# A change to a kernel

A Trainium2 kernel in raw Bass. Each change is traced through the code before it is run; then its result is given, and at the end why.

## The inputs

From the reference program:

~~~python
D_MODEL = 1024
BATCH = 1
SEQ = 512
DEPTH = 1
HEAD_DIM = 64
MIX_WIDTH = D_MODEL
N_GROUPS = 4
GROUP_WIDTH = MIX_WIDTH // N_GROUPS
HEADS_PER_GROUP = GROUP_WIDTH // HEAD_DIM
FOX_HEADS = HEADS_PER_GROUP
MOBA_HEADS = HEADS_PER_GROUP
SB_HEADS = HEADS_PER_GROUP
SWA_HEADS = HEADS_PER_GROUP
SWA_KV_HEADS = SWA_HEADS // 2
SWA_KV_WIDTH = SWA_KV_HEADS * HEAD_DIM
QUERY_BLOCK = 128
MOBA_BLOCK = 256
MOBA_TOPK = 3
MOBA_QUERY_CHUNK = 32
SWA_WINDOW = 128
NUM_BUCKETS = 32
REL_MAX_DISTANCE = 1024
RMS_EPS = 1e-6
FORGET_BIAS_INIT = 2.0
NEG_INF = -1e30
ATTN_SCALE = HEAD_DIM ** -0.5
SPLIT_SIZES = (
    GROUP_WIDTH, GROUP_WIDTH, GROUP_WIDTH, FOX_HEADS, GROUP_WIDTH,
    GROUP_WIDTH, GROUP_WIDTH, GROUP_WIDTH, GROUP_WIDTH,
    GROUP_WIDTH, GROUP_WIDTH, GROUP_WIDTH, GROUP_WIDTH,
    GROUP_WIDTH, SWA_KV_WIDTH, SWA_KV_WIDTH, GROUP_WIDTH,
)
IN_WIDTH = sum(SPLIT_SIZES)
N_NSA_HEADS = 8
N_KV_HEADS = 2
GQA_GROUP = N_NSA_HEADS // N_KV_HEADS
N_BRANCHES = 3
def setup_inputs(seed=0):
    out = dict(first_inputs(seed))
    for name, value in second_inputs(seed + 1).items():
        if name != "x":
            out[name + "_2"] = value
    return out
def setup_inputs(seed=0):
    import zlib
    import numpy as np
    out = dict(_drawn_inputs(seed))
    spreads = {}
    factors = {'norm_gain': 5.256,
     'b_forget': 5.201,
     'fox_qk_gain': 8.0,
     'moba_qk_gain': 8.0,
     'swa_qk_gain': 8.0,
     'sinks': 64.0,
     'rel_bias': 6.99,
     'cmp_pos_k_2': 64.0,
     'gmlp_ln_b_2': 200.0,
     'rel_bias_2': 39.853,
     'norm_mix_pre_2': 8.0,
     'norm_mix_post_2': 21.85,
     'norm_ffn_pre_2': 8.0,
     'norm_ffn_post_2': 25.487,
     'cmp_w1_k_2': 8.0,
     'cmp_w2_k_2': 8.0,
     'cmp_pos_v_2': 8.0,
     'cmp_w1_v_2': 7.229,
     'cmp_w2_v_2': 4.146,
     'gmlp_ln_g_2': 64.0,
     'gmlp_b_s_2': 53.232}
    for name, (base, spread) in spreads.items():
        noise = np.random.default_rng([zlib.crc32(name.encode()), seed]).standard_normal(out[name].shape)
        drawn = base * np.exp(spread * noise) if base else spread * noise
        out[name] = jnp.asarray(drawn.astype(out[name].dtype))
    for name, factor in factors.items():
        out[name] = (out[name] * factor).astype(out[name].dtype)
    return out
~~~

## The kernel

This version passes the check below. Parts that the changes do not touch are left out, as marked.

~~~python
from contextlib import ExitStack
import numpy as np
import concourse.bass as bass
from concourse import mybir
F32 = mybir.dt.float32
F32R = mybir.dt.float32r
BF16 = mybir.dt.bfloat16
ALU = mybir.AluOpType
ACT = mybir.ActivationFunctionType
AX = mybir.AxisListType
P = 128
SEQ = 512
D = 1024
NT = SEQ // P
KD = D // P
HD = 64
EPS = 1e-6
LN_EPS = 1e-5
MASK = -1e30
FLOOR = -1e29
QSCALE = HD ** -0.5
FF = 2816
NCMP = 31
RING = 6
SPINS = (3, 5, 3)
X_ORDER = (0, 2, 1, 3)
FQ, FV, FG = 0, 512, 772
MQ, MV, MG = 1028, 1540, 1796
SQ_, SV, SG_ = 2052, 2564, 2820
WQ, WG = 3076, 3588
CHUNKS1 = [
    [(FQ, 512)],
    [(FV, 260)],
    [(MQ, 512)],
    [(MV, 256), (SV, 256)],
    [(SQ_, 512)],
    [(WQ, 512)],
    [(FG, 256), (MG, 256)],
    [(SG_, 256), (WG, 256)],
]
CHUNKS2 = [[(512, 384), (1280, 24)], [(0, 512)], [(896, 384)], [(1816, 512)], [(1304, 512)]]
W_OUT = [[(0, 512)], [(512, 512)]]
GU_CHUNKS = FF // 256
PLAIN = 2
OPS = ("A11", "S1", "S2", "S3", "A12", "A22", "S4")
UNITS = (0, 1, 2, 3, 0, 4, 1)
OP_SLOTS = 4
LO_BY_DVE = (1, 3)
N_OPS = len(OPS) * (GU_CHUNKS - PLAIN)
DOWN_TILES = FF // P
HALVES = {"out2": (1, 0)}
BY_ROWS = {("out2", 1): 3, ("down", DOWN_TILES - 1): 2}
TOKEN_AT = (0, 1, 3, 2)
TOKEN_IN = (0, 1, 2, 0)
FULL = [[(3, 0, 4)], [(2, 0, 3), (0, 0, 1)], [(1, 0, 2)]]
BAND = [[(1, 0, 2), (2, 1, 2)], [(3, 2, 2), (0, 0, 1)]]
KEYS = [[0], [1, 3], [2]]
KEY_COLS = {0: 0, 1: 512, 3: 896, 2: 1024}
def rel_bucket_of(dist, max_distance):
    half = 16
    d = np.maximum(dist, 0)
    ratio = np.log(np.maximum(d, half).astype(np.float32) / np.float32(half)).astype(np.float32)
    large = half + (ratio / np.float32(np.log(max_distance / half)) * np.float32(half)).astype(np.int32)
    return np.where(d < half, d, np.minimum(large, 31))
def one_hot(dist, valid, max_distance):
    out = np.zeros((33, len(dist)), np.float32)
    b = rel_bucket_of(dist, max_distance)
    out[b[valid], np.nonzero(valid)[0]] = 1.0
    out[32, ~valid] = MASK
    return out
def constants():
    i = np.arange(P)
    tri = (i[:, None] <= i[None, :]).astype(np.float32)
    d_full = 511 - np.arange(640)
    d_band = 255 - np.arange(384)
    b, j = np.divmod(np.arange(1024), 64)
    d_cmp = 16 * (29 - j) + b + 1
    return {
        "ident": np.eye(P, dtype=np.float32),
        "tri_ones": np.concatenate([tri, np.ones((P, 384), np.float32)], 1),
        "suffix": np.ascontiguousarray(tri.T),
        "causal": np.where(i[None, :] > i[:, None], np.float32(-MASK), np.float32(0)),
        "strict": np.where(i[:, None] >= i[None, :], np.float32(MASK), np.float32(0)),
        "hot_full": one_hot(d_full, d_full >= 0, 1024),
        "hot_band": one_hot(d_band, (d_band >= 0) & (d_band < 128), 1024),
        "hot_t5": one_hot(d_full, d_full >= 0, 128),
        "hot_cmp": one_hot(d_cmp, d_cmp >= 0, 128),
    }
def slots_and_groups():
    groups, first = [], {}
    s = 0
    for phase, chunks in (("in1", CHUNKS1), ("out1", W_OUT), ("in2", CHUNKS2), ("out2", W_OUT)):
# ... lines 93 to 110 left out
def halves(phase):
    return HALVES.get(phase, (0, 1))
def k_tile(phase, n):
    return 4 * halves(phase)[n // 4] + n % 4
HEAD_COUNT = {"fox": 4, "moba": 4, "swa": 4, "slc": 8, "win": 8}
# ... lines 116 to 196 left out
LAGGED = {("S", "qt"): 0, ("T", "S"): 1, ("O", "T"): 2, ("qt", "qb"): 3, ("F", "sp_b"): 4, ("OS", "F"): 5, ("CS", "cmpkv"): 6,
# ... lines 198 to 201 left out
PLAN = {'lags': (3, 2, 3, 0, 3, 2, 0, 3, 2, 0, 1, 0, 2, 5, 0, 8, 0, 4, 3, 1, 0, 0, 2, 0, 1, 0, 1), 'norm_fox': (42, 11, 7, 5), 'logf': 63, 'C': (84, 4), 'fox': (83, 8, 3, 7, 10), 'norm_moba': (104, 8, 3, 21), 'moba': (130, 7, 6, 4, 11), 'qt_sb': (162, 3), 'sb': (174, 11, 3, 8, 12, 18, 3, 29), 'norm_swa': (196, 6, 4, 11), 'swa': (232, 5, 1, 5, 10), 'gates1': (234, 260), 'gx_out1': (237, -13), 'xt_out1': (256, 0), 'out1': (69,), 'qt_cmp': (41, 4), 'gates2': 38, 'blocks': 55, 'hidden': (64, 65, 67, 69), 'hid_t': (67, 72), 'cmpkv': 70, 'qt_q': (63, 2), 'qt_slc': (67, 4), 'qt_win': (105, 6), 'cmp': (77, 3, 3, 5, 6), 'slc': (88, 6, 2, 6, 10), 'win': (136, 6, 2, 6, 10), 'gelu': (135, 158), 'gm_a': (138, 4), 'gm_b': (146, 5), 'gm_w': (144, 13), 'gm': (162, 6), 'xt_out2': (182, 1), 'out2': (46, 43, 51, 45), 'pow_fox': (0, 1, 0, 0), 'pow_moba': (0, 0, 0, 0), 'pow_swa': (0, 2, 0, 2)}
def make_timeline(first, n_slots):
    tl = []
    def hi_lo(s):
        if s + 4 < n_slots and (s + 4 < first["down", 0] or s >= first["down", 0]):
            tl.append(("split", s + 4))
    def mm(phase, c, n, per=1):
        for j in range(per):
            hi_lo(first[phase, c] + n * per + j)
        tl.append(("mm", phase, c, n))
    def quarter(phase, c, n, t):
        if t == 0:
            mm(phase, c, n)
        else:
            tl.append(("mq", phase, c, n, t))
# ... lines 217 to 222 left out
    before, held, given = {}, [], {}
    def order(step):
        return 0.5 if step[:2] == ("qt", "cmp") else rank[step[0]]
    def on(q, *steps):
        before.setdefault(q, []).extend(steps)
    def softmax_head(q, name, h, plan, pace, lag_t, lag_o):
        for g in range(len(plan)):
            on(q + pace * g, ("S", name, h, g))
            on(q + pace * g + lag_t, ("T", name, h, g))
            on(q + pace * g + lag_o, ("O", name, h, g))
    def heads(name, plan, start, period, pace, lag_t, lag_o):
        for h in range(HEAD_COUNT[name]):
            softmax_head(start + period * h, name, h, plan, pace, lag_t, lag_o)
    for name in ("fox", "moba", "swa"):
        start, step, lag_b, lag_q = PLAN["norm_" + name]
# ... lines 238 to 262 left out
    def flush(q, product=None):
        def ready(step):
            for other in follows(step):
                if other not in given:
                    return False
                pair = (step[0], other[0])
                if pair in LAGGED and q < given[other] + PLAN["lags"][LAGGED[pair]]:
                    return False
            return True
        held.extend(sorted(before.pop(q, []), key=order))
        moved = True
        while moved:
# ... lines 275 to 299 left out
    def out_product(phase, after, begun):
        hf = halves(phase)[1]
        for c in range(2):
            for n in range(KD):
                if c == 0 and n == begun and after:
                    tl.extend(("gx", phase, t, hf) for t in range(2))
                if (phase, c) == ("out2", 1) and n >= 4:
                    tl.extend([("mm", phase, c, n)] if n < KD - 1 else [])
                    if n == 4:
                        tl.extend(("split", first["gu", 0] + j) for j in range(3))
                elif c or n >= begun:
                    mm(phase, c, n)
# ... lines 312 to 318 left out
                if c == 1 and after:
                    if n == 3:
                        tl.extend(("gx", after, t, 0) for t in range(NT))
                    for t in {4: (0,), 5: (1, 2), 6: (3,)}.get(n, ()):
                        tl.append(("xt", after, t, 0))
            if phase == "out1" or c == 0:
                tl.append(("ev", phase, c))
            if phase == "out2" and c == 0:
                tl.append(("gains",))
                tl.extend(("sqa", t) for t in range(NT))
    tl.extend([("zero", "fox"), ("spin", 0), ("gain_cols",), ("spin", 1)])
    tl.extend(("xp", "in1", t, 0) for t in X_ORDER)
    tl.extend([("spin", 2), ("split", 0), ("xt", "in1", 0, 0), ("xt", "in1", 1, 0), ("split", 1)])
    tl.extend([("xt", "in1", 2, 0), ("xt", "in1", 3, 0), ("split", 2), ("split", 3)])
    for c in range(len(CHUNKS1)):
        for k in range(KD):
            for t in range(NT):
                flush(4 * (8 * c + k) + t, ("in1", c, k))
            if (c, k) == (0, 2):
                tl.extend(("xp", "in1", t, 1) for t in X_ORDER)
                tl.extend(("xt", "in1", q, 1) for q in range(4))
            if (c, k) == (0, 3):
                tl.extend(("sq", "in1", t) for t in range(NT))
                tl.append(("ms", "in1", 0))
            if (c, k) == (0, 4):
                tl.append(("hots",))
            if (c, k) == (0, 6):
                tl.extend([("rows",), ("rows_out",)])
            if (c, k) == (0, 7):
                tl.append(("zero", "moba"))
            if (c, k) == (1, 2):
                tl.extend([("cmp_rows",), ("cmp_rows_out",)])
    rest(256, "out1", PLAN["out1"])
    out_product("out1", "in2", len(PLAN["out1"]))
# ... lines 353 to 363 left out
    start, step, lag_t, lag_b, lag_o = PLAN["cmp"]
# ... lines 365 to 374 left out
        start, step = PLAN[name]
# ... lines 376 to 379 left out
    for c in range(len(CHUNKS2)):
        for k in range(KD):
            if c == 0 and k == 0:
                tl.extend([("gx", "in2", 0, 1), ("gx", "in2", 1, 1)])
            for t in range(NT):
                flush(4 * (8 * c + k) + t, ("in2", c, k))
            if c == 0 and k < 3:
                for t in ((0,), (1,), (2, 3))[k]:
                    tl.append(("xt", "in2", t, 1))
                    if t < 2:
                        tl.append(("gx", "in2", t + 2, 1))
                if k == 2:
                    for t in range(NT):
                        tl.append(("sq", "in2", t))
                    tl.append(("ms", "in2", 0))
    rest(160, "out2", PLAN["out2"])
    out_product("out2", None, len(PLAN["out2"]))
    def finish(t):
        return [("sq", "mix", t), ("ms", "mix", t), ("yg", t)]
    row = [("mm", "out2", 1, KD - 1)] + [("mq", "out2", 1, KD - 1, t) for t in range(1, NT)]
    tl.extend([row[0]] + finish(0))
    tl.extend([row[1], ("gx", "gu", 0, 0)] + finish(1) + [("ycopy", 0)])
    tl.extend([row[2], ("gx", "gu", 1, 0)] + finish(2) + [("xt", "gu", 0, 0), ("xt", "gu", 1, 0), ("ycopy", 1)])
    tl.extend([row[3], ("gx", "gu", 2, 0)] + finish(3) + [("ycopy", 2), ("gx", "gu", 3, 0)])
    tl.extend([("mh", "gu", 0, 0, 0), ("xt", "gu", 2, 0), ("ycopy", 3)])
    tl.extend([("mh", "gu", 0, 1, 0), ("xt", "gu", 3, 0), ("split", first["gu", 0] + 3), ("mh", "gu", 0, 2, 0)])
    tl.append(("gx", "gu", 0, 1))
    for n in range(3):
        hi_lo(first["gu", 0] + n)
        tl.append(("mh", "gu", 0, n, 1))
        for t in ((0,), (1,), (2, 3))[n]:
            if t + 1 < NT:
                tl.append(("gx", "gu", t + 1, 1))
            tl.append(("xt", "gu", t, 1))
    def forms(n):
        if n < N_OPS and OPS[n % 7][0] == "S":
            tl.append(("form", n))
    for c in range(PLAIN):
        for k in range(0 if c else 3, KD):
            mm("gu", c, k)
            if c == 0 and 2 < k < 7:
                tl.extend([("res", k - 3), ("sq", "gu", k - 3)])
            if c == 0 and k == 6:
                tl.append(("ms", "gu"))
            if c == 0 and k == 7:
                tl.extend([("token", 0), ("token", 1)])
            if c == 1 and k < 2:
                tl.append(("token", 2 + k))
            if c == 1 and k == 3:
                tl.append(("ev", "gu", 0))
                forms(1)
                tl.append(("operand", 0))
            if c == 1 and k == 5:
                forms(2)
                tl.append(("operand", 1))
            if c == 1 and k == 6:
                forms(3)
                tl.append(("operand", 2))
        if c:
            tl.append(("ev", "gu", c))
    for n in range(N_OPS):
        c, q = PLAIN + n // 7, n % 7
        forms(n + 4)
        if n + 3 < N_OPS:
            tl.append(("operand", n + 3))
        tl.append(("seventh", n))
        if q == 0 and c > PLAIN:
            tl.append(("second", c - 1))
        if q == 1:
            if c > PLAIN:
                tl.append(("ev", "gu", c - 1))
            tl.append(("keep", c))
        if q == 3:
            tl.append(("sum2", c))
        if q == 4:
            tl.append(("sum3", c))
        if q == 5:
            tl.append(("first", c))
        if q == 6:
            tl.append(("first_act", c))
        if n >= N_OPS - 4:
            tl.append(("act", n - (N_OPS - 4)))
        if n == N_OPS - 1:
            tl.extend(("split", first["down", 0] + j) for j in range(4))
    tl.extend([("second", GU_CHUNKS - 1), ("ev", "gu", GU_CHUNKS - 1)])
    for kt in range(DOWN_TILES):
        if 4 <= kt + 2 < DOWN_TILES:
            tl.append(("act", kt + 2))
        mm("down", kt, 0, 2)
    for t in range(NT):
        tl.extend([("sq", "ffn", t), ("yf", t, 0), ("ms", "ffn", t), ("yf", t, 1), ("post", "ffn", t)])
    tl.insert(tl.index(("qa", "swa", 0)), ("zero", "swa"))
    return tl
def hybrid_two_block_kernel(nc, a, c, out):
    groups, first, n_slots = slots_and_groups()
    timeline = make_timeline(first, n_slots)
    nth, seen = {}, {}
    def kind(step):
        k = step[0]
        if k == "hidden" and step[2]:
            return "hidden_b"
        return {"S": "sc", "Z": "sc", "C": "sc", "CS": "sc", "hidden": "sc", "gm": "sc", "cmpkv": "sc",
                "T": "tr", "F": "tr", "CT": "tr", "hid_t": "tr", "qt": "tr", "gm_w": "tr",
                "OS": "o", "O": "o", "CO": "o", "qa": "ms", "gm_a": "ms"}.get(k, k)
    for step in timeline:
# ... lines 485 to 487 left out
    with ExitStack() as ctx:
        def sem(name):
            return ctx.enter_context(nc.semaphore(name))
        BASE = 16512
        raw_half = [n_part if phase != "down" else chunk % 2 for phase, chunk, n_part, _, _ in groups]
        def at(name, kb, shape, dtype=F32):
            return nc.alloc_sbuf_tensor_at(name, [P] + shape, dtype, offset=BASE + int(kb * 1024))
        XT = at("XT", 0, [KD, 2, SEQ], F32R)
        WR = at("WR", 32, [RING, 2, 512], F32R)
        RAW = at("RAW", 56, [2, 4, 512])
# ... lines 498 to 508 left out
        ONES_AT = 117.75 + 456 / 256
        V_AT = int((139 - ONES_AT) * 256)
# ... lines 511 to 562 left out
        GG = at("GG", 159, [D])
        XG = at("XG", 175, [NT, D])
        YG = at("YG", 191, [NT, D])
# ... lines 566 to 569 left out
        TT = at("TT", 168, [4, 4, 2, 256], F32R)
        AT = TT.rearrange("p i k x n -> p (i k x n)").rearrange("p (j x n) -> p j x n", j=8, x=2)
        RAW_B = at("RAW_B", 72, [2, 4, 512])
        formed = [at("formed0", 200, [4, 256]), at("formed1", 104, [4, 256]), at("formed2", 108, [4, 256])]
        gain_ffn = at("gain_ffn", 113.75, [D])
        half = st[:, 0:4]
# ... lines 576 to 604 left out
        psum = ctx.enter_context(nc.psum_tensor("psum", [P, 8, 512], F32))
        MM = [psum[:, i, :] for i in range(4)]
        SC = [psum[:, 4, :], psum[:, 5, :]]
        TR = psum[:, 6, :]
        OB = psum[:, 7, :]
        XB = [psum[:, 4 + i, :] for i in range(4)]
        SET = [[psum[:, i, :] for i in (4, 5, 0, 1)], [psum[:, i, :] for i in (6, 7, 2, 3)]]
        def unit_bank(c, u):
            return (5 * (c - PLAIN) + u) % 8
        last_units = [unit_bank(GU_CHUNKS - 1, u) for u in range(5)]
        others = [b for b in range(8) if b not in last_units]
        DOWN_BANKS = [[last_units[u] for u in (3, 0, 4, 1)], others + [last_units[2]]]
        DOWN = [[psum[:, b, :] for b in row] for row in DOWN_BANKS]
        def raw_block(c, name):
            raw = RAW_B if (c - PLAIN) % 2 == 0 else RAW
            return raw[:, int(name[2]) - 1, :, 256 * (int(name[1]) - 1):256 * int(name[1])]
        WS = WR.rearrange("p s x n -> p (s x n)").rearrange("p (q k x n) -> p q k x n", q=3, k=4, x=2)
        def operand(n):
            q = (n + 1) % OP_SLOTS
            return XT[:, 0:4, :, 256:512] if q == 3 else WS[:, q, :, :, :]
        def token_block(q):
            if q in (0, 4, 6):
                lo = 0 if q == 0 else 4
                return XT[:, lo:lo + 4, :, 256 if q == 6 else 0:512 if q == 6 else 256]
            return TT[:, {1: 0, 2: 1, 3: 2, 5: 3}[q], :, :, :]
        form_index = {n: sum(OPS[m % 7][0] == "S" for m in range(n)) for n in range(N_OPS)}
        lo_index = {n: sum(((m % 7) in LO_BY_DVE) == ((n % 7) in LO_BY_DVE) for m in range(n)) for n in range(N_OPS)}
        def source(n):
            c, name = PLAIN + n // 7, OPS[n % 7]
            return raw_block(c, name) if name[0] == "A" else formed[form_index[n] % 3][:, :, :]
        def wait_lo(eng, n):
            eng.wait_ge(lo_dve if (n % 7) in LO_BY_DVE else lo_pool, lo_index[n] + 1)
        def wait_raw_used(eng, c):
            eng.wait_ge(formed_done, form_index[7 * (c - PLAIN) + 6] + 1)
            for q in (0, 4, 5):
                wait_lo(eng, 7 * (c - PLAIN) + q)
        rows_d = nc.dram_tensor("rows_scratch", [20, 640], F32, kind="Internal").ap()
        rep_d = nc.dram_tensor("rep_scratch", [20, P, 640], F32, kind="Internal").ap()
        cmp_d = nc.dram_tensor("cmp_scratch", [8, 8, 1025], F32, kind="Internal").ap()
        r_d = nc.dram_tensor("r_scratch", [1, SEQ], F32, kind="Internal").ap()
        repb_d = nc.dram_tensor("repb_scratch", [4, P, 384], F32, kind="Internal").ap()
# ... lines 646 to 666 left out
        v_chain = sem("dve_chain")
# ... lines 668 to 730 left out
        formed_done = sem("weight_sums_formed")
        token_done = sem("token_sums_formed")
        token_hi = sem("token_sums_hi")
        token_lo = sem("token_sums_lo")
# ... lines 735 to 740 left out
        def group_cols(phase, chunk):
            return {"in1": CHUNKS1, "out1": W_OUT, "in2": CHUNKS2, "out2": W_OUT}[phase][chunk]
        weights = {"in1": a["w_in"], "out1": a["w_out"], "in2": a["w_in_2"], "out2": a["w_out_2"],
                   "gu": a["w_gate_up_2"], "down": a["w_down_2"]}
        def evac_engine(phase, chunk, t):
            if phase == "out1":
                return "dve"
            return "act" if t % 2 == 0 else "dve"
        ev_count = {}
        n_act = n_dve = 0
        for step in timeline:
# ... lines 752 to 761 left out
        def wait_evacuated(eng, step, t=NT - 1):
            later = [evac_engine(step[1], step[2], u) for u in range(t + 1, NT)]
            for who, count, done in (("act", ev_act, ev_count[step][0]), ("dve", ev_dve, ev_count[step][1])):
                if done - later.count(who) > 0:
                    eng.wait_ge(count, done - later.count(who))
        HEADS = {"fox": (FULL, 4), "moba": (FULL, 4), "swa": (BAND, 4), "slc": (FULL, 8), "win": (FULL, 8)}
        def prev_head(name, h):
            if h:
                return (name, h - 1)
            return {"fox": None, "moba": ("fox", 3), "swa": ("sb", 3), "slc": ("cmp", 3), "win": ("slc", 7)}[name]
        def last_o(head):
            name, h = head
            if name == "sb":
                return ("OS", h)
            if name == "cmp":
                return ("CO", h)
            return ("O", name, h, len(HEADS[name][0]) - 1)
        def head_index(name, h):
            return {"fox": 0, "moba": 4, "swa": 12, "slc": 0, "win": 8}[name] + h
        def segments(plan, g):
            col = 0
            n = sum(len(x) for x in plan[:g])
            for i, j, m in plan[g]:
                yield i, j, m, col, n
                col += m * P
                n += 1
        def width(plan, g):
            return P * sum(m for _, _, m in plan[g])
        GROUP_AT = [0, 512, 1024]
        KINDS1 = {"fox": 0, "moba": 1, "sb": 2, "swa": 3}
        def q_of(name, h):
            if name in KINDS1:
                return QK1[name][:, h, :]
            return qS[:, h, :]
        def k_of(name, h, x=0):
            if name in KINDS1:
                return QK1[name][:, 4 + h // 2, :]
            return kS[0 if name == "slc" else 1][:, x, h // 4, :]
        def v_of(name, h, j):
            if name in ("slc", "win"):
                return V2[:, j, 0 if name == "slc" else 1, :], h // 4
            if name == "swa":
                return V1[:, j, 768:896], h // 2
            lo = 256 * KINDS1[name] + P * (h // 2)
            return V1[:, j, lo:lo + P], h % 2
        def ones_and_v(name, h, j):
            words = V_AT
            if name in ("slc", "win"):
                at_ = words + 2 * P * j + (0 if name == "slc" else P) + HD * (h // 4)
            elif name == "swa":
                at_ = words + 896 * j + 768 + HD * (h // 2)
            else:
                at_ = words + 896 * j + 256 * KINDS1[name] + HD * h
            return ones_up[:, 0:2 * at_].rearrange("p (x n) -> p x n", x=2)[:, :, 0:HD]
        def bias_of(name, h, i, m):
            if name == "fox":
                return fox_c[:, h, 0:m * P]
            if name == "moba":
                return bias_moba[:, h, 384 - P * i:512]
            if name == "swa":
                return bias_swa[:, h, 256 - m * P:256]
            return bias_t5[:, h, 384 - P * i:512]
        def q_ready(name):
            return {"slc": ("qt", "q", 3), "win": ("qt", "win", 3)}.get(name, ("qt", name, 3))
        high_index = {}
        for step in timeline:
# ... lines 828 to 830 left out
        for step in timeline:
# ... lines 832 to 835 left out
            def copy(o, i):
                if phase == "out2":
                    return eng.activation(o, i, ACT.Copy) if act_ else eng.tensor_copy(o, i)
                r = rr[:, t:t + 1]
                return eng.activation(o, i, ACT.Copy, scale=r) if act_ else eng.tensor_scalar(o, i, r, None, ALU.mult)
# ... lines 841 to 879 left out
        def wait_bank(eng, phase, ch, t):
            if t < NT - 1:
                eng.wait_ge(bank_full, (NT - 1) * chunk_ends.index(("mm", phase, ch, KD - 1)) + t + 1)
            else:
                eng.wait_ge(w_used, first[phase, ch] + KD)
        def by_dve(step):
            return step[3] == 0
        def take_transposed(eng, step):
            _, name, h, g = step
            w = width(HEADS[name][0], g)
            eng.wait_ge(tr_in, nth[step] + 1)
            prev = prev_head(name, h)
            if prev is not None:
                same = prev[0] in HEADS and HEADS[prev[0]][0] is HEADS[name][0]
                eng.wait_ge(o_in, nth[("O", *prev, g) if same else last_o(prev)] + 1)
            dst, src = probT[:, GROUP_AT[g]:GROUP_AT[g] + w], TR[:, 0:w]
            (eng.activation(dst, src, ACT.Copy) if eng is nc.scalar else eng.tensor_copy(dst, src)).then_inc(tr_out, 1)
        def xt_bank(step):
            _, phase, t, hf = step
            if (phase, hf) in (("out1", 0), ("out2", 1)):
                return ("mm", t)
            return ("xb", 2 + t % 2 if phase == "gu" else t % 2 if phase == "in2" else t)
        xt_before, by_bank = {}, {}
        for step in timeline:
# ... lines 904 to 906 left out
        def wait_rows(eng, phase, hf, count):
            eng.wait_ge(count, nth["xt", phase, 3, hf] + 1)
        o_heads = {}
        n_heads = 0
        for step in timeline:
# ... lines 912 to 917 left out
        def _(sp):
            def bcast(dst, src, n):
                return sp.dma_start(dst, src.rearrange("o n -> o n").broadcast_to([P, n]))
            x_v = a["x"].rearrange("o (t p) d -> p (o t) d", p=P)
            raw_count = [0, 0]
            def load_group(g):
# ... lines 924 to 942 left out
                W = weights[phase]
# ... lines 944 to 961 left out
            def load_tables():
                sp.dma_start(tab1[0:32, :], a["rel_bias"]).then_inc(s_tab, 16)
                sp.dma_start(tab2[0:32, :], a["rel_bias_2"]).then_inc(s_tab, 16)
                for name, lo, n in (("hot_full", 0, 640), ("hot_band", 640, 384), ("hot_t5", 1024, 640)):
                    sp.dma_start(hots[0:33, lo:lo + n], c[name]).then_inc(s_tab, 16)
            def small_loads():
                sp.dma_start(tri_raw[:, 0:512], c["tri_ones"]).then_inc(s_const, 16)
                sp.dma_start(tri_raw[:, 512:640], c["suffix"]).then_inc(s_const, 16)
                sp.dma_start(stage[:, 0:128], c["causal"]).then_inc(s_const, 16)
                sp.dma_start(stage[:, 128:256], c["strict"]).then_inc(s_const, 16)
                with nc.allow_non_contiguous_dma(reason="gains as columns: a few hundred words, once"):
                    for n, name in enumerate(("fox_qk_gain", "moba_qk_gain", "swa_qk_gain")):
                        for e in range(2):
                            sp.dma_start(qk_gain[64 * e:64 * e + 64, 2 * n:2 * n + 2],
                                         a[name].rearrange("o j d -> d (o j)")).then_inc(s_const, 16)
                bcast(b_forget, a["b_forget"], 4).then_inc(s_const, 16)
                bcast(minus_sinks, a["sinks"], 4).then_inc(s_const, 16)
            def store_rows():
                sp.wait_ge(tab_out, 4)
                sp.dma_start(rows_d[0:4, 0:640], rows[0:4, 0:640]).then_inc(s_rows, 16)
                sp.dma_start(rows_d[4:8, 0:384], rows[4:8, 640:1024]).then_inc(s_rows, 16)
                sp.dma_start(rows_d[8:16, 0:640], rows[0:8, 1024:1664]).then_inc(s_rows, 16)
            def replicate_full(lo):
                for h in range(lo, lo + 4):
                    sp.dma_start(rep_d[h], rows_d[h:h + 1, :].broadcast_to([P, 640])).then_inc(s_rep, 16)
            def replicate_moba():
                sp.wait_ge(s_rows, 48)
                replicate_full(0)
            def replicate_band():
                for h in range(4):
                    sp.dma_start(repb_d[h], rows_d[4 + h:5 + h, 0:384].broadcast_to([P, 384])).then_inc(s_rep, 16)
            def skewed(dst, rep, h, n, pitch):
                return sp.dma_start(dst, bass.AP(rep.tensor, h * P * pitch + P - 1, [[pitch - 1, P], [1, n]]))
            def load_bias_moba():
                sp.wait_ge(s_rep, 16 * 4)
                for h in range(4):
                    skewed(bias_moba[:, h, :], rep_d, h, 512, 640).then_inc(s_bias1, 16)
            def load_bias_swa():
                sp.wait_ge(s_rep, 16 * 8)
                for h in range(4):
                    skewed(bias_swa[:, h, :], repb_d, h, 256, 384).then_inc(s_bias1, 16)
            def load_bias2():
                sp.wait_ge(sc_in, nth["hidden", 1, 0] + 1)
                for h in range(8):
                    skewed(bias_t5[:, h, :], rep_d, 8 + h, 512, 640).then_inc(s_bias2, 16)
            def load_hot_cmp():
                sp.dma_start(hot_cmp[0:33, :], c["hot_cmp"]).then_inc(s_cmp, 16)
            def store_cmp_rows():
                sp.wait_ge(cmp_out, 2)
                for q in range(8):
                    sp.dma_start(cmp_d[:, q, 0:1024], cmp_rows[0:8, :]).then_inc(s_cmp_rows, 16)
            def load_cmp_bias():
                sp.wait_ge(s_cmp_rows, 16 * 8)
                for i in range(NT):
                    src = bass.AP(cmp_d.tensor, 31 - 8 * i, [[64, P], [8 * 1025, 8], [1, 32]])
                    sp.dma_start(cmp_bias[:, i, :, :], src).then_inc(s_cmp_bias, 16)
            def load_x_again():
                sp.wait_ge(sc_in, nth["S", "swa", 3, 1] + 1)
                sp.dma_start(x_again[:, :, :], x_v).then_inc(s_xa, 16)
            def load_w1(kv):
                if kv:
                    sp.wait_ge(tr_in, nth["F", 3, 2] + 1)
                    sp.wait_ge(sp_done, 4)
                else:
                    wait_evacuated(sp, ("ev", "out1", 1))
                src = a[("cmp_w1_k_2", "cmp_w1_v_2")[kv]]
                sp.dma_start(w1[kv][:, :, :], src.rearrange("o (m p) f -> p (o m) f", p=P)).then_inc(s_w1[kv], 16)
            def load_small2():
                for e in range(2):
                    sp.dma_start(w2k[:, :, 64 * e:64 * e + 64],
                                 a["cmp_w2_k_2"].rearrange("o (f p) d -> p (o f) d", p=P)).then_inc(s_small2, 16)
                sp.dma_start(w2v[:, :, :], a["cmp_w2_v_2"].rearrange("o (f p) d -> p (o f) d", p=P)).then_inc(s_small2, 16)
                with nc.allow_non_contiguous_dma(reason="position rows as columns, once"):
                    for n, name in enumerate(("cmp_pos_k_2", "cmp_pos_v_2")):
                        v = a[name].rearrange("o (m e) d -> e d (o m)", e=2)
                        for e in range(2):
                            sp.dma_start(pos[64 * e:64 * e + 64, 16 * n:16 * n + 16], v[e]).then_inc(s_small2, 16)
                    sp.dma_start(gmlp_b, a["gmlp_b_s_2"].rearrange("o g t -> t (o g)")).then_inc(s_small2, 16)
            def load_gmlp():
                sp.wait_ge(o_out, o_heads["CO", 3])
                sp.wait_ge(tr_in, nth["qt", "win", 3] + 1)
                sp.dma_start(ws_nat[:, :, :], a["gmlp_w_s_2"].rearrange("o g t s -> t (o g) s")).then_inc(s_gm_in, 16)
                bcast(ln_g[:, :], a["gmlp_ln_g_2"], 512).then_inc(s_gm_in, 16)
                bcast(ln_b[:, :], a["gmlp_ln_b_2"], 512).then_inc(s_gm_in, 16)
            def store_r():
                sp.wait_ge(r_ready, nth["ms", "gu"] + 1)
                sp.dma_start(r_d.rearrange("o (p t) -> p (o t)", t=NT), rr_x).then_inc(r_stored, 16)
            def spread_r():
                sp.wait_ge(gx_done, nth["gx", "gu", 3, 1] + 1)
                sp.wait_ge(r_stored, 16)
                sp.dma_start(r_raw[:, :], r_d.broadcast_to([P, SEQ])).then_inc(rbc_done, 16)
            def load_gain(n, name, pre):
                if pre is not None:
                    sp.wait_ge(pre[0], pre[1])
                bcast((gain + [gain_ffn])[n][:, :], a[name], D).then_inc(s_gain, 16)
# ... lines 1057 to 1075 left out
            def load_x(t, hf):
                cols = slice(512 * hf, 512 * hf + 512)
                sp.dma_start(R1[:, t, cols], x_v[:, t, cols]).then_inc(s_x[t][hf], 16)
# ... lines 1079 to 1102 left out
            def product(outp, stationary, moving, start, stop):
                for n, (x, y) in enumerate(((0, 0), (0, 1), (1, 0))):
                    last = pe.matmul(outp, stationary(x), moving(y), start=start and n == 0, stop=stop and n == 2)
                return last
            def distance_rows():
                pe.wait_ge(hots_rounded, 1)
                for n, (bank, table) in enumerate(((SC[0], tab1_parts), (SC[1], tab1_parts), (TR, tab_parts), (OB, tab_parts))):
                    lo, hi = (0, 512, 1024, 1536, 1664)[n:n + 2]
                    for x in range(2):
                        last = pe.matmul(bank[0:8, 0:hi - lo], table[0:33, 8 * x:8 * x + 8], hots_r[0:33, lo:hi],
                                         start=x == 0, stop=x == 1)
                    last.then_inc(tab_done, 1)
            def wait_tr(step):
                if nth[step]:
                    pe.wait_ge(tr_out, nth[step])
                else:
                    pe.wait_ge(tab_out, 3)
            def wait_tile_evacuated(prev, t):
                who = evac_engine(prev[1], prev[2], t)
                done = ev_count[prev][0 if who == "act" else 1]
                mine = [u for u in range(NT) if evac_engine(prev[1], prev[2], u) == who]
                pe.wait_ge(ev_act if who == "act" else ev_dve, done - len(mine) + mine.index(t) + 1)
            def wait_sc(step):
                if nth[step] >= 2:
                    pe.wait_ge(sc_out, nth[step] - 1)
            def wait_bank_read(bank, before):
                for m in reversed(range(before)):
                    c, u = PLAIN + m // 7, UNITS[m % 7]
                    if unit_bank(c, u) == bank:
                        pe.wait_ge(unit_read, 5 * (c - PLAIN) + {2: 1, 3: 2, 0: 3, 4: 4, 1: 5}[u])
                        return
                wait_evacuated(pe, ("ev", "gu", 0 if bank in (4, 5, 0, 1) else 1))
# ... lines 1135 to 1207 left out
                        wait_tile_evacuated(("ev", "in1", 7), t)
                    elif (phase, hf) == ("out2", 1):
                        wait_tile_evacuated(("ev", "in2", 4), t)
# ... lines 1211 to 1520 left out
                elif what == "gm":
                    u = step[1]
                    wait_sc(step)
                    pe.wait_ge(gm_n, NT)
                    pe.wait_ge(tr_out, nth["gm_w", 1] + 1)
                    for q in range(2):
                        g = 2 * u + q
                        last = pe.matmul(SC[nth[step] % 2][:, 256 * q:256 * q + 256], wsT[:, g, :],
                                         zv[:, :, HD * g:HD * g + HD], start=True, stop=True)
                    last.then_inc(sc_in, 1)
        @block.scalar
        def _(act):
            x_rows = a["x"].rearrange("o (t p) d -> p (o t) d", p=P)
            act.dma_start(ident[:, :], c["ident"]).then_inc(s_ident, 16)
            for t in (2, 3):
                act.dma_start(R1[:, t, 0:512], x_rows[:, t, 0:512]).then_inc(s_x[t][0], 16)
            link_n = [0]
            def link(ins):
                link_n[0] += 1
                ins.then_inc(a_chain, 1)
                act.wait_ge(a_chain, link_n[0])
            raw_seen = [0, 0]
            group_of = {}
            for g, (phase, chunk, part, s0, w) in enumerate(groups):
                if phase == "seven":
                    continue
                n = 1 if phase == "down" else (2 if phase == "gu" else len(group_cols(phase, chunk)))
                raw_seen[raw_half[g]] += 16 * n
                for q in range(4):
                    group_of[s0 + q] = (g, q, w, raw_seen[raw_half[g]])
            for step in timeline:
                what = step[0]
                if what == "split":
                    s = step[1]
                    g, q, w, landed = group_of[s]
                    if s < 2:
                        act.wait_ge(s_first[s], 16)
                    else:
                        act.wait_ge(s_raw[raw_half[g]], landed)
                    if first["down", 0] <= s < first["down", 0] + RING:
                        act.wait_ge(sevenths, max(n for n in range(N_OPS) if (n + 1) % OP_SLOTS == s % RING // 2) + 1)
                    elif s >= RING:
                        act.wait_ge(w_used, s - RING + 1)
                    act.activation(WR[:, s % RING, 0, 0:w], RAW[:, raw_half[g], q, 0:w], ACT.Copy).then_inc(w_hi, 1)
                elif what == "token":
                    i = step[1]
                    act.wait_ge(token_done, i + 1)
                    if i == 0:
                        act.wait_ge(xt_lo, nth["xt", "gu", 3, 1] + 1)
                    act.activation(TT[:, TOKEN_AT[i], :, 0, :], formed[TOKEN_IN[i]][:, :, :], ACT.Copy).then_inc(token_hi, 1)
                elif what == "operand":
                    n = step[1]
                    ch, q = PLAIN + n // 7, n % 7
                    if OPS[q][0] == "A":
                        act.wait_ge(s_seven[ch % 2], 64 * ((ch - PLAIN) // 2 + 1))
                    else:
                        act.wait_ge(formed_done, form_index[n] + 1)
                    if n >= OP_SLOTS:
                        act.wait_ge(sevenths, n - OP_SLOTS + 1)
                    else:
                        at_ = (n + 1) % OP_SLOTS
                        used = [s_ for s_ in range(first["gu", 0], first["gu", 1] + KD) if s_ % RING // 2 == at_]
                        act.wait_ge(w_used, max(used) + 1 if at_ < 3 else first["gu", 1] + 4)
                        if at_ == 3:
                            act.wait_ge(token_done, 4)
                    act.activation(operand(n)[:, :, 0, :], source(n), ACT.Copy).then_inc(op_hi, 1)
                elif what == "keep":
                    ch = step[1]
                    act.wait_ge(sevenths, 7 * (ch - PLAIN) + 1)
                    act.wait_ge(ev_dve, ev_count["ev", "gu", ch - 1][1])
                    act.activation(gated[:, 0, :], psum[:, unit_bank(ch, 0), :], ACT.Copy).then_inc(kept, 1)
                elif what in ("first", "second"):
                    ch, half_ = step[1], int(what == "second")
                    act.wait_ge(gate_scaled, 2 * ch + half_ + 1)
                    act.activation(gated[:, 1 - half_, :], gated[:, 1 - half_, :], ACT.Silu).then_inc(gs_done, 1)
                elif what == "gain_cols":
                    act.wait_ge(gain_cols, 1)
                    act.activation(gain[0][:, 0:KD], MM[1][:, 0:KD], ACT.Copy).then_inc(gain_copied, 1)
                elif what == "xt" and step[1] == "in1":
                    _, _, q, hf = step
                    act.wait_ge(xt_in, nth[step] + 1)
                    if (q, hf) == (0, 0):
                        act.wait_ge(gain_copied, 1)
                    act.activation(XT[:, 4 * hf + q, 0, :], XB[q], ACT.Copy, scale=gain[0][:, 4 * hf + q:4 * hf + q + 1]).then_inc(xt_hi, 1)
                elif what == "xt":
                    _, phase, t, hf = step
                    act.wait_ge(xt_in, nth[step] + 1)
                    if (phase, hf) == ("gu", 0):
                        wait_bank(act, "out2", 1, t)
# ... lines 1610 to 1771 left out
        def _(dve):
            link_n = [0]
            def link(ins):
                link_n[0] += 1
                ins.then_inc(v_chain, 1)
                dve.wait_ge(v_chain, link_n[0])
# ... lines 1778 to 1796 left out
            for step in timeline:
# ... lines 1798 to 1972 left out
                elif what == "qt":
# ... lines 1974 to 1976 left out
                    if name in KINDS1:
# ... lines 1978 to 1985 left out
                        parts = [(slice(0, 64), by_head[0:64, :, 0, :], 0), (slice(64, 128), by_head[64:128, :, 1, :], 0),
                                 (slice(0, 128), QK1[name][:, 4:6, tok], 1)]
                        for own, to, part in parts:
                            if name == "sb":
                                last = dve.tensor_scalar(to, q_k[own, part], QSCALE if part == 0 else 1.0, None, ALU.mult)
                            else:
                                gcol = 2 * {"fox": 0, "moba": 1, "swa": 2}[name] + part
                                last = dve.tensor_scalar(to, q_k[own, part], qk_gain[own, gcol:gcol + 1], None, ALU.mult)
                    elif name == "q":
                        dve.wait_ge(high_done, high_index[step])
# ... lines 1996 to 2204 left out
                    i = step[1]
                    dve.wait_ge(o_in, nth[step] + 1)
                    if i == 0:
                        dve.wait_ge(sc_in, nth["hidden", 1, 0] + 1)
                    dve.tensor_tensor(R1[:, i, 0:512].rearrange("p (h d) -> p h d", h=8), OB.rearrange("p (h d) -> p h d", h=8),
                                      cf8[:, 8 * i:8 * i + 8].unsqueeze(2).broadcast_to([P, 8, HD]), ALU.mult).then_inc(o_out, 1)
                elif what == "gm_w":
                    u = step[1]
                    dve.wait_ge(tr_in, nth[step] + 1)
                    dve.tensor_tensor(wsT[:, 4 * u:4 * u + 4, :], TR.rearrange("p (q n) -> p q n", q=4),
                                      tri[:, 0:P].bitcast(F32).unsqueeze(1).broadcast_to([P, 4, P]), ALU.mult).then_inc(tr_out, 1)
                elif what == "gm_a":
                    t = step[1]
                    dve.wait_ge(gelu_done, t + 1)
                    z = zv[:, t, :]
                    link(dve.tensor_reduce(negmu[:, t:t + 1], z, AX.X, ALU.add))
                    link(dve.tensor_scalar(negmu[:, t:t + 1], negmu[:, t:t + 1], 1.0 / 512, None, ALU.mult))
                    link(dve.tensor_scalar(z, z, negmu[:, t:t + 1], None, ALU.subtract))
                    link(dve.tensor_tensor_reduce(sq[:, :], z, z, 1.0, 0.0, ALU.mult, ALU.add, ss_g[:, t:t + 1]))
                    dve.tensor_scalar(ss_g[:, t:t + 1], ss_g[:, t:t + 1], 1.0 / 512, LN_EPS, ALU.mult, ALU.add).then_inc(ms_ready, 1)
                elif what == "gm_b":
                    t = step[1]
                    z = zv[:, t, :]
                    dve.wait_ge(r_ready, nth["gm_a", t] + 1)
                    dve.wait_ge(s_gm_in, 48)
                    link(dve.scalar_tensor_tensor(out=z, in0=z, scalar=rr_g[:, t:t + 1], in1=ln_g[:, :], op0=ALU.mult, op1=ALU.mult))
                    dve.tensor_tensor(z, z, ln_b[:, :], ALU.add).then_inc(gm_n, 1)
                elif what == "gm":
                    u = step[1]
                    dve.wait_ge(sc_in, nth[step] + 1)
                    dve.wait_ge(gelu_done, 2 * NT)
                    for q in range(2):
                        g = 2 * u + q
                        dst = R1[:, :, 512 + HD * g:512 + HD * g + HD]
                        last = dve.scalar_tensor_tensor(out=dst, in0=SC[nth[step] % 2][:, 256 * q:256 * q + 256].rearrange("p (n d) -> p n d", n=4),
                                                        scalar=gmlp_b[:, g:g + 1], in1=dst, op0=ALU.add, op1=ALU.mult)
                    last.then_inc(sc_out, 1)
                elif what == "act":
                    kt = step[1]
                    dve.wait_ge(act_hi, kt + 1)
                    dve.tensor_tensor(AT[:, kt % 8, 1, :], actT[:, kt, :], AT[:, kt % 8, 0, :].bitcast(F32), ALU.subtract).then_inc(act_lo, 1)
                elif what == "token":
                    i = step[1]
                    to = formed[TOKEN_IN[i]][:, :, :]
                    def x_block(k_half, t_half, part):
                        return XT[:, 4 * k_half:4 * k_half + 4, part, 256 * t_half:256 * t_half + 256].bitcast(F32)
                    if i in (0, 3):
                        if i == 3:
                            dve.wait_ge(token_lo, 3)
                        k_late, k_early = (0, 0) if i == 0 else (1, 0)
                        t_early = 0 if i == 0 else 1
                        other = formed[1][:, :, :]
                        link(dve.tensor_tensor(to, x_block(k_late, 1, 0), x_block(k_early, t_early, 0), ALU.subtract))
                        link(dve.tensor_tensor(other, x_block(k_late, 1, 1), x_block(k_early, t_early, 1), ALU.subtract))
                        dve.tensor_tensor(to, to, other, ALU.add).then_inc(token_done, 1)
                    elif i == 1:
                        link(dve.tensor_tensor(to, x_block(1, 1, 0), formed[0][:, :, :], ALU.subtract))
                        dve.tensor_tensor(to, to, x_block(1, 1, 1), ALU.add).then_inc(token_done, 1)
                    else:
                        link(dve.tensor_tensor(to, formed[1][:, :, :], x_block(1, 0, 0), ALU.subtract))
                        dve.tensor_tensor(to, to, x_block(1, 0, 1), ALU.subtract).then_inc(token_done, 1)
                    dve.wait_ge(token_done, i + 1)
                    dve.wait_ge(token_hi, i + 1)
                    dve.tensor_tensor(TT[:, TOKEN_AT[i], :, 1, :], to, TT[:, TOKEN_AT[i], :, 0, :].bitcast(F32), ALU.subtract).then_inc(token_lo, 1)
                elif what == "form":
                    n = step[1]
                    c, name = PLAIN + n // 7, OPS[n % 7]
                    m = form_index[n]
                    to = source(n)
                    if name == "S1":
                        dve.wait_ge(s_seven[c % 2], 64 * ((c - PLAIN) // 2 + 1))
                    if m >= 3:
                        wait_lo(dve, [o for o in range(n) if form_index[o] == m - 3 and OPS[o % 7][0] == "S"][0])
                        dve.wait_ge(formed_done, m)
                    else:
                        dve.wait_ge(token_lo, 4)
                    if name == "S1":
                        ins = dve.tensor_tensor(to, raw_block(c, "A21"), raw_block(c, "A22"), ALU.add)
                    elif name == "S2":
                        dve.wait_ge(formed_done, m)
                        ins = dve.tensor_tensor(to, source(n - 1), raw_block(c, "A11"), ALU.subtract)
                    elif name == "S3":
                        ins = dve.tensor_tensor(to, raw_block(c, "A11"), raw_block(c, "A21"), ALU.subtract)
                    else:
                        dve.wait_ge(formed_done, m - 1)
                        ins = dve.tensor_tensor(to, raw_block(c, "A12"), source(n - 4), ALU.subtract)
                    ins.then_inc(formed_done, 1)
                elif what == "operand" and step[1] % 7 in LO_BY_DVE:
                    n = step[1]
                    dve.wait_ge(op_hi, n + 1)
                    w = operand(n)
                    dve.tensor_tensor(w[:, :, 1, :], source(n), w[:, :, 0, :].bitcast(F32), ALU.subtract).then_inc(lo_dve, 1)
                elif what == "sum2":
                    c = step[1]
                    dve.wait_ge(sevenths, 7 * (c - PLAIN) + 3)
                    dve.wait_ge(kept, c - PLAIN + 1)
                    dve.tensor_tensor(gated[:, 0, :], psum[:, unit_bank(c, 2), :], gated[:, 0, :], ALU.add).then_inc(unit_read, 1)
                elif what == "sum3":
                    c = step[1]
                    n0 = 7 * (c - PLAIN)
                    u3 = actT[:, 2 * c:2 * c + 2, 0:256]
                    c22 = actT[:, 2 * c:2 * c + 2, 256:512]
                    if c == PLAIN:
                        dve.wait_ge(sq_done, nth["sq", "gu", 3] + 1)
                    dve.wait_ge(sevenths, n0 + 4)
                    dve.wait_ge(unit_read, 5 * (c - PLAIN) + 1)
# ... lines 2311 to 2350 left out
        def _(pool):
# ... lines 2352 to 2363 left out
            for step in order:
# ... lines 2365 to 2374 left out
                if what == "operand":
                    n = step[1]
                    if n % 7 in LO_BY_DVE:
                        continue
                    pool.wait_ge(op_hi, n + 1)
# ... lines 2380 to 2407 left out
_INS = [
# ... lines 2409 to 2413 left out
def kernel(**inputs):
# ... lines 2415 to 2418 left out
    for name in _INS:
        v = np.ascontiguousarray(inputs[name])
        arrays[f"in_{name}_dram"] = v
        args[name] = nc.dram_tensor(f"in_{name}_dram", v.shape, mybir.dt.from_np(v.dtype), kind="ExternalInput").ap()
    for name, v in constants().items():
        arrays[f"const_{name}_dram"] = v
        consts[name] = nc.dram_tensor(f"const_{name}_dram", v.shape, mybir.dt.from_np(v.dtype), kind="ExternalInput").ap()
    out = nc.dram_tensor("out_0_dram", (1, SEQ, D), F32, kind="ExternalOutput").ap()
# ... lines 2427 to 2430 left out
~~~

## The check

Each version is built for the chip and then run in the instruction-level simulator with its race detector on. The run must end, and the outputs must be finite and agree with the reference within bounds. A version can fail by a data race, a semaphore race, a deadlock, NaN or inf, wrong values, a read of memory that it has not written, or a refusal by the build. The simulator fills memory that was never written with NaN and refuses most reads of bytes that still belong to an earlier tile. The race detector takes semaphore waits and drains, with what follows from them, as order. Queue order serves between TensorE's matmuls and transposes, except in the row-tile case below; on another engine it does not order a compute instruction's write after an earlier compute instruction's read, whatever the distance. It also counts as data races, when nothing orders them, two engines on one PSUM bank and 32-partition quadrant, reads included; two matmuls from different row tiles of one tiling mode into one bank and quadrant; and two Pool instructions in which different Q7 cores both read or both write the same 16 partitions, the cores being counted from each operand's start partition. A wait on an engine's compute instruction covers its earlier compute instructions. Most reads of SBUF or PSUM bytes last written under another tensor's name are refused, padding included.

## Change 1, to the kernel above

~~~diff
--- before.py
+++ after.py
@@ -45,7 +45,7 @@
 OPS = ("A11", "S1", "S2", "S3", "A12", "A22", "S4")
 UNITS = (0, 1, 2, 3, 0, 4, 1)
 OP_SLOTS = 4
-LO_BY_DVE = (1, 3)
+LO_BY_DVE = (0, 1, 2, 3, 5, 6)
 N_OPS = len(OPS) * (GU_CHUNKS - PLAIN)
 DOWN_TILES = FF // P
 HALVES = {"out2": (1, 0)}
@@ -422,17 +422,19 @@
             if c == 0 and k == 6:
                 tl.append(("ms", "gu"))
             if c == 0 and k == 7:
-                tl.extend([("token", 0), ("token", 1)])
-            if c == 1 and k < 2:
-                tl.append(("token", 2 + k))
+                tl.extend([("token", 0), ("token", 1), ("token", 2)])
+            if c == 1 and k == 1:
+                tl.append(("token_split", 0))
+            if c == 1 and k == 2:
+                tl.extend([("token_split", 1), ("token_split", 2), ("token", 3)])
             if c == 1 and k == 3:
-                tl.append(("ev", "gu", 0))
+                tl.extend([("ev", "gu", 0), ("token_split", 3)])
                 forms(1)
                 tl.append(("operand", 0))
-            if c == 1 and k == 5:
+            if c == 1 and k == 4:
                 forms(2)
                 tl.append(("operand", 1))
-            if c == 1 and k == 6:
+            if c == 1 and k == 5:
                 forms(3)
                 tl.append(("operand", 2))
         if c:
@@ -1562,7 +1564,7 @@
                     elif s >= RING:
                         act.wait_ge(w_used, s - RING + 1)
                     act.activation(WR[:, s % RING, 0, 0:w], RAW[:, raw_half[g], q, 0:w], ACT.Copy).then_inc(w_hi, 1)
-                elif what == "token":
+                elif what == "token_split":
                     i = step[1]
                     act.wait_ge(token_done, i + 1)
                     if i == 0:
@@ -2246,6 +2248,8 @@
                 elif what == "token":
                     i = step[1]
                     to = formed[TOKEN_IN[i]][:, :, :]
+                    if i:
+                        dve.wait_ge(token_done, i)
                     def x_block(k_half, t_half, part):
                         return XT[:, 4 * k_half:4 * k_half + 4, part, 256 * t_half:256 * t_half + 256].bitcast(F32)
                     if i in (0, 3):
@@ -2263,6 +2267,9 @@
                     else:
                         link(dve.tensor_tensor(to, formed[1][:, :, :], x_block(1, 0, 0), ALU.subtract))
                         dve.tensor_tensor(to, to, x_block(1, 0, 1), ALU.subtract).then_inc(token_done, 1)
+                elif what == "token_split":
+                    i = step[1]
+                    to = formed[TOKEN_IN[i]][:, :, :]
                     dve.wait_ge(token_done, i + 1)
                     dve.wait_ge(token_hi, i + 1)
                     dve.tensor_tensor(TT[:, TOKEN_AT[i], :, 1, :], to, TT[:, TOKEN_AT[i], :, 0, :].bitcast(F32), ALU.subtract).then_inc(token_lo, 1)
~~~

### Trace

1. The diff, hunk by hunk.
   - `LO_BY_DVE` goes from (1, 3) to (0, 1, 2, 3, 5, 6). This touches `lo_index`, `wait_lo`, `lo_dve`, `lo_pool`, and the engine that writes part 1 of `operand(n)`.
   - Timeline: tokens 0, 1, 2 follow gu 0 k=7. `token_split` 0 follows gu 1 k=1. Splits 1, 2 and token 3 follow k=2. Split 3 follows `ev gu 0` at k=3. Operands 1 and 2 move from k=5, 6 to k=4, 5.
   - ScalarE: the `TT` high copy moves to `token_split`.
   - VectorE: `token` gains `wait_ge(token_done, i)` for i > 0. The low part, with its `token_hi` wait and `token_lo` increment, moves to `token_split`.

2. Does `formed` hold the right sums when the splits run late? `TOKEN_IN = (0, 1, 2, 0)`.
   - Token 0 writes formed0, with formed1 as scratch. Token 1 overwrites formed1 and reads formed0. Token 2 writes formed2 and reads formed1.
   - After the three, formed0, 1, 2 hold sums 0, 1, 2. Splits 0, 1, 2 read exactly those.
   - Token 3 writes formed0 and formed1 only after split 2 in the list. It waits `token_lo` >= 3, and each `token_lo` increment follows `wait_ge(token_hi, i + 1)`. Both engines' reads of formed0 and formed1 are therefore complete.

3. Are token-to-token accesses ordered? The old low part waited `token_done` i+1, and that wait has moved away. The Trainium skill, "VectorE: DVE Perf Modes", says the drain does not make a same-engine read after write safe.
   - Token 1 overwrites formed1 after token 0's last instruction read it, and reads formed0. `wait_ge(token_done, 1)` closes both.
   - Token 2 waits for 2 before reading formed1. Token 3 waits for 3, which also covers token 2's read of formed1. Inside each token the `link` remains.

4. Token 1 used to run after `token_hi` >= 1, and so behind ScalarE's wait on `xt_lo`. Can it now read an unfinished `XT[:, 4:8]`?
   - The source of those parts is a PSUM bank, which GpSimd cannot read. ScalarE writes the high part, so the low part falls to VectorE, though its lines are left out. A low part subtracts the high part, so it must have followed it.
   - Those `xt` steps precede token 0 on VectorE. Waiting on token 0's completion covers all earlier VectorE instructions, and through them the high writes. The printed lines support this order.

5. Token 2's first write of formed2 (108 to 112 KiB) no longer follows `token_hi` >= 2. Could an older ScalarE or Pool access to those bytes be open?
   - formed1, the adjacent 4 KiB, was already written by token 0 without any ScalarE wait. `RAW_B` ends at 88 and `gain_ffn` starts at 113.75. The other names placed there are in left-out lines, so nothing more can be established. `TT` (168 to 200) is written later than before, and ScalarE still takes `xt_lo` at i = 0.

6. Do the first forms overwrite a token sum? `forms(1)` is listed after `token_split` 3. For m < 3 it has `dve.wait_ge(token_lo, 4)`. The fourth increment comes from split 3, already issued on the same queue. It can be met, and it covers the ScalarE reads too.

7. Can operand 1, moved earlier, block ScalarE while PE still needs it? The slot counts are 64 + 16 + 40 + 16 = 136 before gu, taking eight slots per chunk, so gu 1 is slots 144 to 151.
   - Operand 0: at_ = 1, slots 146 and 147, waits `w_used` >= 148, product k=3. It sits after k=3, as before.
   - Operand 1: at_ = 2, slots 148 and 149, waits `w_used` >= 150, product k=5, yet it now sits after k=4.
   - Product k=5 needs split 149. `hi_lo` issues split s+4 before product s, so 149 came before k=1 and 151 before k=3. No gu split is left behind this wait. VectorE stops on `op_hi` >= 2 likewise, and k=5 is not the start of a bank group. No cycle forms.
   - Operand 2: at_ = 3, waits `w_used` >= 148 and `token_done` >= 4. Token 3 is listed at k=2. Operand 3 waits `w_used` >= 152 in loop n=0, after all gu products.

8. Operand 2's low part is now a VectorE write to `XT[:, 0:4, 1, 256:512]`, the block tokens 0 and 3 read. ScalarE waits `token_done` >= 4 before its high copy, and VectorE waits `op_hi` >= 3. The reads are ordered before the write, and products k=0..3 are covered by 148.

9. In the steady loop VectorE now waits on operands in loops q = 2, 3, 4, 5, 6, 0. Operand n+3 needs `sevenths` >= n, so product n-1 must not need a later VectorE step.
   - Loop q=2 needs product q=1, unit 1, bank (5j+1)%8. The last user is unit 3 two chunks back.
   - Loop q=3 needs unit 2, last used by unit 4 two chunks back.
   - Loop q=4 needs unit 3, last used by unit 0 of the previous chunk. That is read count 3, and it belongs to that chunk's earlier steps.
   - Loop q=6 needs unit 4, last used by unit 1 of the previous chunk. That is count 5, due by `second` or `ev`, listed in loops q=0 and q=1.
   - Loop q=5 needs product q=4 into unit 0. `keep`, listed in loop q=1, needs product q=0 and `ev gu c-1`, both listed before it.
   - For the first chunk, the `ev gu 0` and `ev gu 1` steps lie before the loop.

10. Do the low counters and buffer reuse still agree? `lo_index` counts members of the same class.
    - For n = 0..3 on VectorE it is 0, 1, 2, 3. n=4 is Pool 0, n=5 and n=6 are 4 and 5, n=7 is 6. Issue order matches, and each semaphore has one incrementing engine.
    - `wait_raw_used` waits on q 0, 4, 5 through `wait_lo`, so it picks `lo_dve`, `lo_pool`, `lo_dve`.
    - Form n=6 (m=3) waits on n=1, form 8 (m=4) on n=2, form 9 on n=3, form 10 (m=6) on n=6. Operand 6 was issued in loop 3 and form 10 comes in loop 6. Form 13 (m=7) waits on n=8, issued in loop 5, against loop 9. No self-wait precedes its increment.
    - For the last chunk, operand N_OPS-1 is issued in loop N_OPS-4, before `act` 0. The order is consistent.

11. Operand legality: the low subtraction is SBUF by SBUF of equal shape [P, 4, 256], the form VectorE already ran for q = 1 and 3. Every operand spans all 128 partitions, so the two inputs start in one quadrant. Each slot overwrite follows `sevenths`, or `w_used` for operands 0 to 3, through `op_hi`.

12. Left out: Pool's construction of `order` and PE's `seventh` waits. Nothing printed makes them depend on where a token sits. The riskiest new access is token 1's read and overwrite with no `token_hi` wait, closed by `dve.wait_ge(token_done, i)`. After it comes operand 1's earlier place, closed by the splits running four slots ahead. The arithmetic is unchanged, so the forecast is a pass, with the unseen owners of formed2's bytes and the unseen Pool order as the remaining doubt.

Verdict before the run: it passes the check (chance of passing: 85 in 100).

### Result

The version passed the check. It also gave the right result on a Trainium2 chip.

## Why change 1 passed

A near version failed with a data race:

~~~text
RaceCondition: Single-core race (core 0)
READ(formed0_124) without proper synchronization with prior op WRITE(formed0_124) which is DVE instruction #857, but this READ is only synchronized with DVE instructions through #856.
Prior Instruction I-9938 : DVE TensorTensor wait:S[dve_chain]>=153 out=[dt.float32@formed0_124_set:[[1024, 128], [1, 1024]]] in=[dt.float32@formed0_124_set:[[1024, 128], [1, 1024]], dt.float32@formed1_125_set:[[1024, 128], [1, 1024]]] op=AluOpType.add  update:S[token_sums_formed]++1
[cut]
~~~

From that version to this one:

~~~diff
--- before.py
+++ after.py
@@ -2249,4 +2249,6 @@
                     i = step[1]
                     to = formed[TOKEN_IN[i]][:, :, :]
+                    if i:
+                        dve.wait_ge(token_done, i)
                     def x_block(k_half, t_half, part):
                         return XT[:, 4 * k_half:4 * k_half + 4, part, 256 * t_half:256 * t_half + 256].bitcast(F32)
~~~

The easiest place to break was one token sum feeding the next. In the original, each `token` ended with `dve.wait_ge(token_done, i + 1)` before its low part, so the next token's VectorE instructions were ordered behind the sum. Change 1 moves that wait into `token_split`, while tokens 0, 1 and 2 now run back to back. Token 1 starts with `x_block(1, 1, 0), formed[0][:, :, :]`, a read of what token 0's last add wrote. That add increments `token_done` and is not inside `link`.

The new `if i: dve.wait_ge(token_done, i)` restores the order: 1 before token 1, 2 before token 2 reads formed1, 3 before token 3 rewrites formed0 and formed1.

The near version lacks just these lines. Its message names the prior write as I-9938, the add into formed0 that updates `token_sums_formed`. The read is synchronized only through DVE instruction #856, one short of #857. The reader is not printed and is likely token 1's first subtraction.

The deciding rule comes from the message, and the Trainium skill, "VectorE: DVE Perf Modes", agrees: the drain does not make a same-engine read after write safe.

Later reuse also holds: token 3 waits `token_lo` >= 3 and the first forms wait `token_lo` >= 4. The reported result includes a correct chip run of this version; no chip run of the near version is shown.

The trace in hindsight. The forecast was right. Step 3 decided it: it saw that the old wait had moved and closed each token-to-token access with the new one. Recounted: gu 1 is slots 144 to 151; operands 0, 1, 2 and 3 wait `w_used` >= 148, 150, 148 and 152; form 10 waits on operand 6, and form 13 on operand 8.

Step 4 inferred from left-out lines that VectorE writes the `XT` low parts. Step 5 could not name the earlier owners of formed2's bytes. Steps 7 and 9 leaned on unseen PE waits, and step 12 on Pool's unseen order. The pass settles for the simulator that none of these produced a race or a deadlock; it does not show which left-out line closes each.

To carry over. When a VectorE step is split and its closing wait moves to a later step, check that each next VectorE instruction reading or overwriting the result is still behind a wait that covers the producer, or an explicit drain, since neither queue order nor the drain that follows every VectorE op by itself makes the read safe.
